# A change to a kernel

A Trainium2 kernel in raw Bass. Each change is traced through the code before it is run; then its result is given, and at the end why.

## The inputs

From the reference program:

~~~python
D_MODEL = 2048
BATCH = 1
SEQ = 256
DEPTH = 2
GRID_W = 64
CTX_LEN = 256
N_MIXERS = 2
N_ATTN = (DEPTH + N_MIXERS - 1) // N_MIXERS
N_CONV = DEPTH // N_MIXERS
DIFF_HEADS = 8
HEAD_DIM = 128
V_HEAD_DIM = 2 * HEAD_DIM
QK_WIDTH = DIFF_HEADS * 2 * HEAD_DIM
V_WIDTH = DIFF_HEADS * V_HEAD_DIM
QKV_WIDTH = 2 * QK_WIDTH + V_WIDTH
ROPE_THETA = 10000.0
Q_BLOCK = 128
CONV_W = 3
D_FF = 5632
N_MOD = 6
EPS = 1e-6
kernel_name = "hybrid_diffattn_shortconv_dit_trunk"
_drawn_inputs = setup_inputs
def setup_inputs(seed: int = 0) -> dict:
    key = jax.random.key(seed)
    ks = jax.random.split(key, 24)
    f32 = jnp.float32
    nrm = lambda k, shape, s: jax.random.normal(k, shape, f32) * s
    d = D_MODEL
    return {
        "x": nrm(ks[0], (BATCH, SEQ, d), 1.0),
        "c": nrm(ks[1], (BATCH, d), 1.0),
        "ctx": nrm(ks[2], (BATCH, CTX_LEN, d), 1.0),
        "c_ctx": nrm(ks[3], (d,), 1.0),
        "w_ada": nrm(ks[4], (DEPTH, d, N_MOD * d), 0.5 * d ** -0.5),
        "b_ada": nrm(ks[5], (DEPTH, N_MOD * d), 0.02),
        "attn_w_qkv": nrm(ks[6], (N_ATTN, d, QKV_WIDTH), d ** -0.5),
        "attn_w_o": nrm(ks[7], (N_ATTN, V_WIDTH, d), V_WIDTH ** -0.5),
        "attn_lambda_q1": nrm(ks[8], (N_ATTN, HEAD_DIM), 0.1),
        "attn_lambda_k1": nrm(ks[9], (N_ATTN, HEAD_DIM), 0.1),
        "attn_lambda_q2": nrm(ks[10], (N_ATTN, HEAD_DIM), 0.1),
        "attn_lambda_k2": nrm(ks[11], (N_ATTN, HEAD_DIM), 0.1),
        "attn_subln_gain": 1.0 + nrm(ks[12], (N_ATTN, V_HEAD_DIM), 0.02),
        "sconv_w_in": nrm(ks[13], (N_CONV, d, 3 * d), d ** -0.5),
        "sconv_conv": nrm(ks[14], (N_CONV, CONV_W, d), CONV_W ** -0.5),
        "sconv_w_out": nrm(ks[15], (N_CONV, d, d), d ** -0.5),
        "ffn_w_up": nrm(ks[16], (DEPTH, d, 2 * D_FF), d ** -0.5),
        "ffn_conv": nrm(ks[17], (DEPTH, CONV_W, 2 * D_FF), CONV_W ** -0.5),
        "ffn_w_down": nrm(ks[18], (DEPTH, D_FF, d), D_FF ** -0.5),
        "final_gain": 1.0 + nrm(ks[19], (d,), 0.02),
    }
def setup_inputs(seed=0):
    import zlib
    import numpy as np
    out = dict(_drawn_inputs(seed))
    spreads = {}
    factors = {'attn_lambda_q1': 5.025,
     'attn_lambda_k1': 6.644,
     'attn_lambda_q2': 5.146,
     'attn_lambda_k2': 4.212,
     'attn_subln_gain': 8.0,
     'final_gain': 2.919}
    for name, (base, spread) in spreads.items():
        noise = np.random.default_rng([zlib.crc32(name.encode()), seed]).standard_normal(out[name].shape)
        drawn = base * np.exp(spread * noise) if base else spread * noise
        out[name] = __import__('jax').numpy.asarray(drawn.astype(out[name].dtype))
    for name, factor in factors.items():
        out[name] = (out[name] * factor).astype(out[name].dtype)
    return out
~~~

## The kernel

This version passes the check below. Parts that the changes do not touch are left out, as marked.

~~~python
import concourse.bass as bass
from concourse import mybir
from contextlib import ExitStack
import math
F32 = mybir.dt.float32
F32R = mybir.dt.float32r
ACT = mybir.ActivationFunctionType
ALU = mybir.AluOpType
AX_X = mybir.AxisListType.X
P = 128
D = 2048
T = 256
KT = D // P
HEADS = 8
# ... lines 15 to 18 left out
HEAD_DIM = 128
SCALE = HEAD_DIM ** -0.5
# ... lines 21 to 31 left out
UNITS, SLABS = {}, {}
# ... lines 33 to 39 left out
SCONV = 246 + 3 * 88
VECS = 246 + 3 * 88 + 3 * 16 + 3 * 88
SH1, SC1, G1, SH2, SC2, G2 = (16 * n for n in range(6))
ADA_AT = {"k": 0, "v": 8, "up0": 16, "dn0": 20, "sin": 28, "up1": 36}
def down_tiles(k):
    return (4 * k, 4) if k < 8 else (32 + 3 * (k - 8), 3)
def program(nc, x, c, ctx_in, c_ctx, w_ada, b_ada, w_qkv, w_o, lq1, lk1, lq2, lk2, subln, w_in, conv_in,
# ... lines 47 to 54 left out
    with ExitStack() as scope:
        KB = 1024
# ... lines 57 to 59 left out
        at_res = at_u + 96 * KB
# ... lines 61 to 66 left out
        def at(name, shape, dt, offset):
            return nc.alloc_sbuf_tensor_at(name, shape, dt, offset=offset)
        def little(name, shape, dt=F32):
            n = 4
            for k in shape[1:]:
                n *= k
            n = (n + 31) // 32 * 32
            t = at(name, shape, dt, small[0])
            small[0] += n
            return t
        xs = at("xs", [P, KT, 2 * T], F32R, at_x)
        res = at("res", [P, KT, T], F32, at_res)
# ... lines 79 to 87 left out
        ctx_tok = at("ctx_tok", [P, 2, D], F32, at_u + 16 * KB)
        xn_l = at("xn_l", [P, KT, T], F32, at_res)
        xn_c = at("xn_c", [P, KT, T], F32, at_u + 32 * KB)
        start_ring = at("start_ring", [P, 4, 2, ADA_COLS], F32, at_u + 48 * KB)
        vec_rows = at("vec_rows", [P, 8, P], F32, at_hi)
        mod_rows = at("mod_rows", [2, 2, ADA_COLS], F32, at_hi + 4 * KB)
        squares = at("squares", [P, D], F32, at_lo)
        k_t = at("k_t", [P, 2 * HEADS, 2 * T], F32, at_u)
# ... lines 96 to 108 stand in the diff
        rope_sin = at("rope_sin", [P, T], F32, at_res + 5 * KB)
        act = at("act", [P, FT, 2 * T], F32R, at_u)
        z = at("z", [P, KT, 2 * T], F32R, at_u)
        y = at("y", [P, 2, T], F32, at_u + 88 * KB)
        part_a = at("part_a", [P, 2, T], F32, at_u + 90 * KB)
        part_b = at("part_b", [P, 2, T], F32, at_u + 92 * KB)
        part_c = at("part_c", [P, 2, T], F32, at_u + 94 * KB)
        out_tok = at("out_tok", [P, 2, D], F32, at_x)
        ident = little("ident", [P, P])
        ones = little("ones", [P, P])
        vec = little("vec", [P, VECS])
        cond = little("cond", [P, 2, KT])
        ctx_mod = little("ctx_mod", [P, 32])
        row_sum = little("row_sum", [P, 4])
        row_var = little("row_var", [P, 4])
        row_inv = little("row_inv", [P, 4])
        row_rstd = little("row_rstd", [P, 4])
        lam_prod = little("lam_prod", [P, 2])
# ... lines 127 to 137 stand in the diff
        assert small[0] <= nc.sbuf_usable_end, (small[0], nc.sbuf_usable_end)
        ps = scope.enter_context(nc.psum_tensor("ps", [P, 8, 512], F32))
        sem = lambda name: scope.enter_context(nc.semaphore(name))
        vecs_loaded, ident_loaded, x_loaded, ctx_loaded = sem("vecs_loaded"), sem("ident_loaded"), sem("x_loaded"), sem("ctx_loaded")
        rope_loaded = sem("rope_loaded")
        start_full = [sem(f"start_full{n}") for n in range(4)]
        start_used = sem("start_used")
        ones_made, vecs_turned, vecs_made, plus_one = sem("ones_made"), sem("vecs_turned"), sem("vecs_made"), sem("plus_one")
        cond_made, lam_multiplied, lam_summed, lam_exped, lam_part, lam_made = (
            sem("cond_made"), sem("lam_multiplied"), sem("lam_summed"), sem("lam_exped"), sem("lam_part"), sem("lam_made"))
        rows_squared, rows_var, rows_inv, rows_rstd, rows_normed = (
            sem("rows_squared"), sem("rows_var"), sem("rows_inv"), sem("rows_rstd"), sem("rows_normed"))
        xn_turned, xn_kept = sem("xn_turned"), sem("xn_kept")
        mod_copied, mod_turned, mod_made, h_made, h_hi = (
            sem("mod_copied"), sem("mod_turned"), sem("mod_made"), sem("h_made"), sem("h_hi"))
        raw_full = [sem(f"raw_full{n}") for n in range(RING)]
        hi_made, lo_made, w_used = sem("hi_made"), sem("lo_made"), sem("w_used")
        ada_full = [sem(f"ada_full{n}") for n in range(ADA_SLOTS_KV)]
        ada_step, ada_reduced, ada_added = sem("ada_step"), sem("ada_reduced"), sem("ada_added")
        a_copied, acc_read = sem("a_copied"), sem("acc_read")
        ctx_copied, ctx_read = sem("ctx_copied"), sem("ctx_read")
        xs_ready = sem("xs_ready")
        rot_made, rope_part, rope_done = sem("rot_made"), sem("rope_part"), sem("rope_done")
        taps_mid, taps_first, taps_done = sem("taps_mid"), sem("taps_first"), sem("taps_done")
        silu_made, gated, act_hi_made, act_made = sem("silu_made"), sem("gated"), sem("act_hi_made"), sem("act_made")
        gx_made, z_mul, z_hi_made, z_made = sem("gx_made"), sem("z_mul"), sem("z_hi_made"), sem("z_made")
# ... lines 164 to 171 stand in the diff
        o_var, o_inverted, o_root, o_normed, o_turned, o_gained, o_hi = (
            sem("o_var"), sem("o_inverted"), sem("o_root"), sem("o_normed"), sem("o_turned"), sem("o_gained"), sem("o_hi"))
        xt_turned, xt_kept, xt_loaded = sem("xt_turned"), sem("xt_kept"), sem("xt_loaded")
        fin_gained, fin_turned, fin_kept, fin_stored = sem("fin_gained"), sem("fin_turned"), sem("fin_kept"), sem("fin_stored")
        fin_scaled = [sem("fin_scaled0"), sem("fin_scaled1")]
        block = scope.enter_context(nc.Block())
        def wait(eng, s, n):
            if isinstance(n, int) and n <= 0:
                return
            eng.wait_ge(s, n)
        def loop(eng, n, body):
            body(0)
# ... lines 184 to 189 stand in the diff
                body(i, True)
            with eng.Fori(4, FT // 4) as i:
                body(i, False)
        @block.sync
        def _(sp):
            def first_modulation(g, back=0):
                for half, first in ((0, SC1 * P), (1, SH1 * P)):
                    for q in range(8):
                        n = 16 * g + (8 * half + q - 16 * back)
                        wait(sp, start_used, n - 3)
# ... lines 200 to 205 left out
            def load(quad, slot, w, tile, n_tiles, col):
                wait(sp, lo_made, 4 * quad + slot - 3)
# ... lines 208 to 263 left out
        def _(se):
# ... lines 265 to 283 left out
            for n, (loaded, tok) in enumerate(((x_loaded, x_tok), (ctx_loaded, ctx_tok))):
                se.wait_ge(loaded, 16)
                for t in range(2):
                    wait(se, rows_squared, 2 * n + t)
                    nc.scalar.activation(squares[:, :], tok[:, t, :], ACT.Square,
                                         accum_out=row_sum[:, 2 * n + t:2 * n + t + 1]).then_inc(rows_squared, 1)
            se.wait_ge(rows_inv, 1)
            nc.scalar.activation(row_rstd[:, :], row_inv[:, :], ACT.Sqrt).then_inc(rows_rstd, 1)
            def first_modulation(g):
# ... lines 293 to 300 left out
                for m, (xn, dst) in enumerate(((xn_l, xs), (xn_c, cs))):
                    table = ctx_mod if m else vec
                    for k in range(4):
                        last = nc.scalar.activation(
                            xn[:, bass.ds(4 * g + k, 1), :], xn[:, bass.ds(4 * g + k, 1), :], ACT.Identity,
                            scale=table[:, bass.ds(4 * g + (SC1 + k), 1)], bias=table[:, bass.ds(4 * g + (SH1 + k), 1)])
# ... lines 307 to 339 left out
            def res_point(k, phase, s, h, n_res, per_slab=4):
# ... lines 341 to 343 left out
                if k == 3:
                    se.wait_ge(res_made, s + (n_res + 1))
                    wait(se, sq_added, s + n_res)
                    nc.scalar.activation(part_c[:, :, :], res[:, bass.ds(2 * s, 2), :], ACT.Square).then_inc(sq_made, 1)
                    if phase == "dn1":
                        gained(s)
            def gained(s):
                wait(se, fin_turned, s)
                for m in range(2):
                    last = nc.scalar.activation(part_a[:, m, :], res[:, bass.ds(2 * s + m, 1), :], ACT.Copy,
                                                scale=vec[:, bass.ds(2 * s + (FGAIN + m), 1)])
                last.then_inc(fin_gained, 1)
            def keep_rows(s, h):
                se.wait_ge(fin_turned, s + 1)
                nc.scalar.activation(out_tok[:, :, bass.ds(2 * P * s, 2 * P)],
                                     ps[:, 4 + h, :].rearrange("p (t f) -> p t f", t=2), ACT.Copy).then_inc(fin_kept, 1)
            def norm_tail(n_norm, table):
                se.wait_ge(inv_made, n_norm + 1)
                nc.scalar.activation(part_c[:, 1, :], part_c[:, 0, :], ACT.Sqrt).then_inc(rstd_made, 1)
                def two(i):
                    for b, part in ((0, part_a), (1, part_b)):
                        n = 2 * i + b
                        se.wait_ge(xm_made, n + (8 * n_norm + 1))
                        for m in range(2):
                            last = nc.scalar.activation(part[:, m, :], part[:, m, :], ACT.Identity,
                                                        scale=vec[:, bass.ds(2 * n + (table + 16 + m), 1)],
                                                        bias=vec[:, bass.ds(2 * n + (table + m), 1)])
                        last.then_inc(xh_made, 1)
                        se.wait_ge(xh_made, n + (8 * n_norm + 1))
                        nc.scalar.activation(xs[:, bass.ds(2 * n, 2), 0:T], part[:, :, :], ACT.Copy).then_inc(xh_hi, 1)
                with se.Fori(0, 4) as i:
                    two(i)
            def up_copy(phase, j, which, h):
                wait(se, taps_done, 2 * j + (TAPS[phase] + which))
                copy_a(phase, 2 * j + which, 2 * h, y[:, :, :])
            def up_mid(phase, j, which, part):
                se.wait_ge(acc_read, 2 * j + (SLABS[phase] + which + 1))
                for m in range(2):
                    last = nc.scalar.activation(part[:, m, :], y[:, m, :], ACT.Copy,
                                                scale=vec[:, bass.ds(2 * j + tap_column(phase, which, m, 1), 1)])
# ... lines 384 to 387 left out
            def up_hi(phase, j):
                se.wait_ge(gated, j + (PAIRS[phase] + 1))
                nc.scalar.activation(act[:, bass.ds(2 * j, 2), 0:T], part_a[:, :, :], ACT.Copy).then_inc(act_hi_made, 1)
            def g_point(k, phase, j, h):
                if k == 2:
                    up_copy(phase, j, 0, h)
                if k == 3:
                    wait(se, act_made, j + PAIRS[phase])
                    up_mid(phase, j, 0, part_a)
            def v_up_point(k, phase, j, h):
                if k == 0:
                    up_silu(phase, j)
                if k == 2:
                    up_copy(phase, j, 1, h)
                if k == 3:
                    up_mid(phase, j, 1, part_b)
            first = lambda i, h: isinstance(i, int) and h == 0
            def k_pair(i):
                for h in range(2):
                    for k in range(4):
                        hi(2 * i + h, k)
                        if not first(i, h):
                            k_point(k, 2 * i + (h - 1), 1 - h)
            loop(se, 4, k_pair)
            def v_pair(i):
                for h in range(2):
                    for k in range(4):
                        hi(2 * i + (UNITS["v"] // 4 + h), k)
                        if first(i, h):
                            k_point(k, 7, 1)
# ... lines 418 to 423 stand in the diff
                        hi(2 * i + (UNITS["q"] // 4 + h), k)
                        if first(i, h):
# ... lines 426 to 464 stand in the diff
                    for b in range(2):
                        h = 2 * i + b
                        se.wait_ge(o_turned, h + 1)
                        wait(se, xs_ready, h + (8 - 1))
                        for m in range(2):
                            last = nc.scalar.activation(o_feat[:, b, m, :], ps[:, b, T * m:T * m + T], ACT.Copy, scale=gain_o[:, m:m + 1])
                        last.then_inc(o_gained, 1)
# ... lines 472 to 492 stand in the diff
                def four(i, ada):
                    for p in range(2):
                        for h in range(2):
                            for k in range(4):
# ... lines 497 to 520 left out
            def o_tail(k):
                res_point(k, "o", 7, 1, RES["o"])
                if k == 3:
                    se.wait_ge(ada_added, 12)
# ... lines 525 to 527 left out
            def sin_point(k, j, h, which):
                if which == 0:
                    if k == 2:
                        wait(se, gx_made, j)
                        copy_a("sin", 3 * j, 2 * h, part_a[:, :, :])
                elif which == 1:
                    if k == 2:
                        wait(se, taps_done, j + TAPS["sin"])
                        copy_a("sin", 3 * j + 1, 2 * h, y[:, :, :])
                    if k == 3:
                        se.wait_ge(gx_made, j + 1)
                        wait(se, z_mul, j)
                        for m in range(2):
                            last = nc.scalar.activation(part_b[:, m, :], y[:, m, :], ACT.Copy,
                                                        scale=vec[:, bass.ds(2 * j + (SCONV + 16 + m), 1)])
# ... lines 543 to 588 left out
        def _(ve):
# ... lines 590 to 647 left out
            def ada_chunk(j, q, sums=ada_sum, buffers=1):
# ... lines 649 to 654 left out
                for b in range(2):
# ... lines 656 to 660 left out
                    else:
                        ve.wait_ge(ada_step, 16 * j + t)
                        nc.vector.scalar_tensor_tensor(out=sums[:, :], in0=w, scalar=scalar, in1=sums[:, :],
                                                       op0=ALU.mult, op1=ALU.add).then_inc(ada_step, 1)
            def ada_add(j):
                ve.wait_ge(ada_reduced, j + 1)
                v = vec[:, bass.ds(4 * j + 4 * ADA_FIRST, 4)]
                nc.vector.tensor_tensor(v, v, ps[:, 6, 0:4], ALU.add).then_inc(ada_added, 1)
# ... lines 669 to 687 left out
            def add_b(n, bank, dst):
                ve.wait_ge(a_copied, n + 1)
                nc.vector.tensor_tensor(dst, dst, ps[:, bank:bank + 2, T:2 * T], ALU.add).then_inc(acc_read, 1)
            two = lambda t: t[:, :].unsqueeze(1).broadcast_to([P, 2, T])
            def rope(r, dst, n_slabs):
                if isinstance(r, int) and r == 0:
                    ve.wait_ge(rope_loaded, 32)
                ve.wait_ge(acc_read, n_slabs + 1)
                nc.vector.tensor_tensor(dst, y_qk[:, :, :], two(rope_cos), ALU.mult)
                ve.wait_ge(rot_made, r + 1)
                nc.vector.tensor_tensor(rot[:, :, :], rot[:, :, :], two(rope_sin), ALU.mult).then_inc(rope_part, 1)
                ve.wait_ge(rope_part, r + 1)
                nc.vector.tensor_tensor(dst, dst, rot[:, :, :], ALU.add).then_inc(rope_done, 1)
            def k_point(k, s, h):
                if k == 2:
                    kc = k_t[:, bass.ds(2 * s, 2), T:2 * T]
                    ve.wait_ge(ctx_copied, s + 1)
                    nc.vector.tensor_tensor(kc, kc, ps[:, 2:4, T:2 * T], ALU.add).then_inc(ctx_read, 1)
                    add_b(s, 4 * h, y_qk[:, :, :])
                if k == 3:
                    rope(s, k_t[:, bass.ds(2 * s, 2), 0:T], s)
            def v_point(k, s, h):
                if k == 2:
                    ve.wait_ge(a_copied, s + (SLABS["v"] + 1))
                    nc.vector.tensor_copy(v_rows[:, 2:4, bass.ds(s * SLAB, SLAB)], ps[:, 2:4, 0:SLAB]).then_inc(acc_read, 1)
            def q_point(k, s, h):
# ... lines 714 to 720 stand in the diff
                    add_b(n, 2 * h, y[:, :, :])
                    ve.wait_ge(acc_read, n + 1)
                    for m in range(2):
                        r_ = res[:, bass.ds(2 * s + m, 1), :]
                        last = nc.vector.scalar_tensor_tensor(out=r_, in0=y[:, m:m + 1, :], scalar=vec[:, bass.ds(2 * s + (gate + m), 1)],
                                                              in1=r_, op0=ALU.mult, op1=ALU.add)
                    last.then_inc(res_made, 1)
                if k == 3:
# ... lines 729 to 732 left out
                    else:
                        ve.wait_ge(sq_added, n)
                        nc.vector.tensor_tensor(part_b[:, :, :], part_b[:, :, :], part_c[:, :, :], ALU.add).then_inc(sq_added, 1)
            def norm_tail(n_norm):
                ve.wait_ge(sq_used, n_norm + 1)
                nc.vector.tensor_scalar(part_c[:, 1, :], ps[:, 7, 0:T], 1.0 / D, EPS, ALU.mult, ALU.add).then_inc(var_made, 1)
                ve.wait_ge(var_made, n_norm + 1)
                nc.vector.reciprocal(part_c[:, 0, :], part_c[:, 1, :]).then_inc(inv_made, 1)
# ... lines 741 to 743 left out
                def scaled(n, b):
                    nc.vector.tensor_tensor(parts[b][:, :, :], res[:, bass.ds(2 * n, 2), :], rstd, ALU.mult).then_inc(xm_made, 1)
# ... lines 746 to 782 left out
            def gate_pair(phase, j):
                n = j + PAIRS[phase]
                ve.wait_ge(silu_made, n + 1)
                ve.wait_ge(taps_done, 2 * j + (TAPS[phase] + 2))
                nc.vector.tensor_tensor(part_a[:, :, :], part_a[:, :, :], part_b[:, :, :], ALU.mult).then_inc(gated, 1)
            def low_pair(phase, j):
                ve.wait_ge(act_hi_made, j + (PAIRS[phase] + 1))
                nc.vector.tensor_tensor(act[:, bass.ds(2 * j, 2), T:2 * T], part_a[:, :, :], act[:, bass.ds(2 * j, 2), 0:T],
                                        ALU.subtract).then_inc(act_made, 1)
            first = lambda i, h: isinstance(i, int) and h == 0
            def k_pair(i):
                for h in range(2):
                    for k in range(4):
                        lo(2 * i + h, k)
                        if not first(i, h):
                            k_point(k, 2 * i + (h - 1), 1 - h)
                        ada_in_pair("k", i, h, k)
            loop(ve, 4, k_pair)
            def v_pair(i):
                for h in range(2):
                    for k in range(4):
                        lo(2 * i + (UNITS["v"] // 4 + h), k)
                        if first(i, h):
                            k_point(k, 7, 1)
                        else:
# ... lines 808 to 813 stand in the diff
                        lo(2 * i + (UNITS["q"] // 4 + h), k)
                        if first(i, h):
                            v_point(k, 7, 1)
                            if k == 3:
# ... lines 818 to 854 stand in the diff
                nc.vector.reciprocal(o_inv[:, :, :], o_sum[:, :, :]).then_inc(o_inverted, 1)
                ve.wait_ge(o_root, 1)
                ve.wait_ge(o_copied, 2 * HEADS)
                def scaled(h):
                    for t in range(2):
                        o = o_rows[:, t, bass.ds(T * h, T)]
                        last = nc.vector.tensor_scalar(o, o, o_rstd[:, t, bass.ds(h, 1)], None, ALU.mult)
                    last.then_inc(o_normed, 1)
# ... lines 863 to 873 left out
                low(7, 1)
            def o_pair(i):
                for h in range(2):
                    for k in range(4):
# ... lines 878 to 887 stand in the diff
                def four(i, ada):
                    for p in range(2):
                        for h in range(2):
                            for k in range(4):
# ... lines 892 to 995 left out
        def _(pe):
            mm = nc.tensor.matmul
# ... lines 998 to 1014 left out
            def mod_turn(n, b):
                pe.wait_ge(mod_copied, n + 1)
                wait(pe, mod_made, n - 1)
# ... lines 1018 to 1028 left out
            for n, tok in enumerate((x_tok, ctx_tok)):
                pe.wait_ge(rows_normed, 2 * n + 2)
                for i in range(8):
                    wait(pe, xn_kept, 8 * n + i - 1)
# ... lines 1033 to 1050 left out
            def ada_reduce(j, sums=ada_sum):
                pe.wait_ge(ada_step, 16 * j + 16)
                wait(pe, ada_added, j)
# ... lines 1054 to 1056 left out
            def ada_in_pair(phase, i, h, k):
                if h == 0 and k == 0 and not (isinstance(i, int) and phase == "k"):
                    ada_reduce(2 * i + (ADA_AT[phase] - 1), ada_sum_b)
                if h == 1 and k == 0:
                    ada_reduce(2 * i + ADA_AT[phase], ada_sum)
            def sum_squares(n_norm):
                pe.wait_ge(sq_added, 8 * (n_norm + 1))
                for m in range(2):
                    last = mm(ps[:, 7, 0:T], ones[:, :], part_b[:, m, :], start=(m == 0), stop=(m == 1))
                last.then_inc(sq_used, 1)
            first = lambda i, h: isinstance(i, int) and h == 0
            def k_pair(i):
                for h in range(2):
                    wait(pe, acc_read, 2 * i + (h - 1))
                    for k in range(4):
                        if first(i, h):
                            pe.wait_ge(xs_ready, 2 * (k + 1))
                        pe.wait_ge(lo_made, 8 * i + (4 * h + k + 1))
                        for src, bank in ((xs, 4 * h), (cs, 2)):
                            if src is cs and k == 0:
                                wait(pe, ctx_read, 2 * i + h)
# ... lines 1078 to 1085 left out
            def v_pair(i):
                for h in range(2):
                    if first(i, h):
                        pe.wait_ge(acc_read, SLABS["v"] - 1)
                        pe.wait_ge(ctx_read, SLABS["v"])
                    for k in range(4):
                        pe.wait_ge(lo_made, 8 * i + (UNITS["v"] + 4 * h + k + 1))
                        for src, bank in ((xs, 4 * h), (cs, 2)):
                            if src is cs and k == 0 and not first(i, h):
                                pe.wait_ge(acc_read, 2 * i + (SLABS["v"] + h))
                            for t in range(4):
                                for n in range(2):
                                    x_hi = src[:, 4 * k + t, P * n:P * n + P]
                                    x_lo = src[:, 4 * k + t, T + P * n:T + P * n + P]
                                    mm(ps[:, bank + n, 0:SLAB], x_hi, w_hi[:, k, t, :], start=(k == 0 and t == 0), stop=False)
                                    mm(ps[:, bank + n, 0:SLAB], x_hi, w_lo[:, k, t, :], start=False, stop=False)
                                    last = mm(ps[:, bank + n, 0:SLAB], x_lo, w_hi[:, k, t, :], start=False, stop=(k == 3 and t == 3))
# ... lines 1103 to 1159 stand in the diff
                    for k in range(2):
                        for t in range(2):
# ... lines 1162 to 1168 stand in the diff
                        pe.wait_ge(acc_read, 2 * i + (SLABS[phase] + h - 1))
                    if first(i, h - 1):
                        pe.wait_ge(acc_read, SLABS[phase])
                    for k in range(4):
# ... lines 1173 to 1178 stand in the diff
                    pe.wait_ge(o_gained, 8)
            loop(pe, 4, lambda i: narrow("o", i, xs, ready=all_heads))
            def up(phase, n_ready, n_norm):
                sum_squares(n_norm)
                def four(i, ada):
                    for p in range(2):
                        for h in range(2):
                            g = 2 * p + h
                            if first(i, g) or first(i, g - 1):
                                pe.wait_ge(acc_read, SLABS[phase])
                            else:
                                pe.wait_ge(acc_read, 4 * i + (SLABS[phase] + g - 1))
# ... lines 1191 to 1197 left out
            def turn_rows(s, h):
                pe.wait_ge(fin_gained, s + 1)
                wait(pe, fin_kept, s - 1)
# ... lines 1201 to 1204 left out
            def down(phase, ada):
                def pair(i):
                    for h in range(2):
                        if first(i, h) or first(i, h - 1):
                            pe.wait_ge(acc_read, SLABS[phase] + h - 1)
                        else:
                            pe.wait_ge(acc_read, 2 * i + (SLABS[phase] + h - 1))
# ... lines 1212 to 1226 left out
            def sin_six(i):
                for n in range(6):
                    if first(i, n) or first(i, n - 1):
                        pe.wait_ge(acc_read, SLABS["sin"])
# ... lines 1231 to 1294 left out
~~~

## The check

Each version is built for the chip and then run in the instruction-level simulator with its race detector on. The run must end, and the outputs must be finite and agree with the reference within bounds. A version can fail by a data race, a semaphore race, a deadlock, NaN or inf, wrong values, a read of memory that it has not written, or a refusal by the build. The simulator fills memory that was never written with NaN and refuses most reads of bytes that still belong to an earlier tile.

## Change 1, to the kernel above

~~~diff
--- before.py
+++ after.py
@@ -96,13 +96,12 @@
         v_rows = at("v_rows", [P, 4, D], F32, at_u + 32 * KB)
         cs = at("cs", [P, KT, 2 * T], F32R, at_u + 64 * KB)
         attn = at_u + 64 * KB
-        probs = at("probs", [P, 4, 512], F32, attn)
-        a_t = at("a_t", [P, 2, 512], F32, attn + 8 * KB)
-        q_head = at("q_head", [P, 2, T], F32, attn + 12 * KB)
-        o_square = at("o_square", [P, T], F32, attn + 14 * KB)
-        q_t = at("q_t", [P, 2 * HEADS, T], F32, attn + 16 * KB)
-        o_rows = at("o_rows", [P, 2, D], F32, at_res)
-        o_feat = at("o_feat", [P, 2, 2, T], F32, attn)
+        probs = at("probs", [P, 2, 512], F32, attn)
+        a_t = at("a_t", [P, 2, 512], F32, attn + 4 * KB)
+        q_head = at("q_head", [P, 2, 2, T], F32, attn + 8 * KB)
+        o_square = at("o_square", [P, T], F32, attn + 12 * KB)
+        o_feat = at("o_feat", [P, 2, 2, T], F32, attn + 12 * KB)
+        o_rows = at("o_rows", [P, 2, D], F32, attn + 16 * KB)
         y_qk = at("y_qk", [P, 2, T], F32, at_res)
         rot = at("rot", [P, 2, T], F32, at_res + 2 * KB)
         rope_cos = at("rope_cos", [P, T], F32, at_res + 4 * KB)
@@ -127,11 +126,11 @@
         lam_exp = little("lam_exp", [P, 2])
         neg_lam = little("neg_lam", [P, 1])
         gain_o = little("gain_o", [P, 2])
-        s_max = little("s_max", [P, 4])
-        s_neg = little("s_neg", [P, 4])
-        s_sum = little("s_sum", [P, 4])
-        s_inv = little("s_inv", [P, 4])
-        s_lam = little("s_lam", [P, 2])
+        s_max = little("s_max", [P, 2])
+        s_neg = little("s_neg", [P, 2])
+        s_sum = little("s_sum", [P, 2])
+        s_inv = little("s_inv", [P, 2])
+        s_lam = little("s_lam", [P, 1])
         o_sum = little("o_sum", [P, 2, HEADS])
         o_inv = little("o_inv", [P, 2, HEADS])
         o_rstd = little("o_rstd", [P, 2, HEADS])
@@ -164,8 +163,7 @@
         res_made, sq_made, sq_added, sq_used = sem("res_made"), sem("sq_made"), sem("sq_added"), sem("sq_used")
         var_made, inv_made, rstd_made, xm_made, xh_made, xh_hi = (
             sem("var_made"), sem("inv_made"), sem("rstd_made"), sem("xm_made"), sem("xh_made"), sem("xh_hi"))
-        qh_made, scores_made, max_made, neg_made, exp_done = (
-            sem("qh_made"), sem("scores_made"), sem("max_made"), sem("neg_made"), sem("exp_done"))
+        scores_made, max_made, neg_made, exp_done = sem("scores_made"), sem("max_made"), sem("neg_made"), sem("exp_done")
         sum_inv, lam_scaled, p1_scaled, a_made = sem("sum_inv"), sem("lam_scaled"), sem("p1_scaled"), sem("a_made")
         at_made, at_copied, o_made, o_copied, o_squared = (
             sem("at_made"), sem("at_copied"), sem("o_made"), sem("o_copied"), sem("o_squared"))
@@ -184,6 +182,11 @@
             if n > 1:
                 with eng.Fori(1, n) as i:
                     body(i)
+        def q_loop(eng, body):
+            body(0)
+            body(1)
+            with eng.Fori(2, 4) as i:
+                body(i)
         def up_loop(eng, body):
             body(0, True)
             with eng.Fori(1, 4) as i:
@@ -418,6 +421,38 @@
                         else:
                             v_point(k, 2 * i + (h - 1), 1 - h)
             loop(se, 4, v_pair)
+            def exponentials(h, t):
+                n = 2 * h + t
+                se.wait_ge(neg_made, n + 1)
+                wait(se, at_made, n)
+                for b in range(2):
+                    nc.scalar.activation(probs[:, b, :], ps[:, 4 + b, :], ACT.Exp, scale=SCALE, bias=s_neg[:, b:b + 1],
+                                         accum_out=s_sum[:, b:b + 1]).then_inc(exp_done, 1)
+            def keep_a(h, t):
+                n = 2 * h + t
+                se.wait_ge(at_made, n + 1)
+                wait(se, o_made, n - 1)
+                nc.scalar.activation(a_t[:, t, :], ps[:, 6, :], ACT.Copy).then_inc(at_copied, 1)
+            def square_o(h):
+                for t in range(2):
+                    n = 2 * h + t
+                    se.wait_ge(o_copied, n + 1)
+                    wait(se, o_squared, n)
+                    nc.scalar.activation(o_square[:, :], o_rows[:, t, bass.ds(T * h, T)], ACT.Square,
+                                         accum_out=o_sum[:, t, bass.ds(h, 1)]).then_inc(o_squared, 1)
+            def attention_point(k, h):
+                at = lambda m: not isinstance(h, int) or 0 <= h + m < HEADS
+                if k == 0:
+                    if at(-1):
+                        exponentials(h + (-1), 1)
+                    if at(-2):
+                        square_o(h + (-2))
+                if k == 1 and at(-1):
+                    keep_a(h + (-1), 1)
+                if k == 2 and at(0):
+                    exponentials(h, 0)
+                if k == 3 and at(0):
+                    keep_a(h, 0)
             def q_pair(i):
                 for h in range(2):
                     for k in range(4):
@@ -426,39 +461,9 @@
                             v_point(k, 7, 1)
                         else:
                             q_point(k, 2 * i + (h - 1), 1 - h)
-            loop(se, 4, q_pair)
-            def attention():
-                def take_q(h):
-                    wait(se, scores_made, 4 * h)
-                    nc.scalar.activation(q_head[:, :, :], q_t[:, bass.ds(2 * h, 2), :], ACT.Copy).then_inc(qh_made, 1)
-                def square_o(h):
-                    for t in range(2):
-                        se.wait_ge(o_copied, 2 * h + (t + 1))
-                        wait(se, o_squared, 2 * h + t)
-                        nc.scalar.activation(o_square[:, :], o_rows[:, t, bass.ds(T * h, T)], ACT.Square,
-                                             accum_out=o_sum[:, t, bass.ds(h, 1)]).then_inc(o_squared, 1)
-                def head(h, at_start, at_end):
-                    se.wait_ge(neg_made, h + 1)
-                    for n in range(4):
-                        if n % 2 == 0:
-                            wait(se, at_made, 2 * h + (n // 2 - 1))
-                        nc.scalar.activation(probs[:, n, :], ps[:, n, :], ACT.Exp, scale=SCALE, bias=s_neg[:, n:n + 1],
-                                             accum_out=s_sum[:, n:n + 1]).then_inc(exp_done, 1)
-                    if not at_end:
-                        take_q(h + 1)
-                    if not at_start:
-                        square_o(h + (-1))
-                    for t in range(2):
-                        se.wait_ge(at_made, 2 * h + (t + 1))
-                        wait(se, o_made, 2 * h + (t - 1))
-                        nc.scalar.activation(a_t[:, t, :], ps[:, 4 + t, :], ACT.Copy).then_inc(at_copied, 1)
-                se.wait_ge(rope_done, 16)
-                take_q(0)
-                head(0, True, False)
-                with se.Fori(1, HEADS - 1) as h:
-                    head(h, False, False)
-                head(HEADS - 1, False, True)
-                square_o(HEADS - 1)
+                        attention_point(k, 2 * i + (h - 2))
+            q_loop(se, q_pair)
+            def heads_to_features():
                 se.wait_ge(o_inverted, 1)
                 nc.scalar.activation(o_rstd[:, :, :], o_inv[:, :, :], ACT.Sqrt).then_inc(o_root, 1)
                 def gain(i):
@@ -472,21 +477,26 @@
                         se.wait_ge(o_gained, h + 1)
                         nc.scalar.activation(xs[:, bass.ds(2 * h, 2), 0:T], o_feat[:, b, :, :], ACT.Copy).then_inc(o_hi, 1)
                 loop(se, 4, gain)
-                def keep_x(i):
-                    for b in range(2):
-                        n = 2 * i + b
-                        se.wait_ge(xt_turned, n + 1)
-                        nc.scalar.activation(res[:, bass.ds(2 * n, 2), :], ps[:, 4 + b, :].rearrange("p (k t) -> p k t", k=2), ACT.Copy).then_inc(xt_kept, 1)
-                loop(se, 4, keep_x)
+            def keep_x(i):
+                for b in range(2):
+                    n = 2 * i + b
+                    se.wait_ge(xt_turned, n + 1)
+                    nc.scalar.activation(res[:, bass.ds(2 * n, 2), :], ps[:, 4 + b, :].rearrange("p (k t) -> p k t", k=2), ACT.Copy).then_inc(xt_kept, 1)
             def o_pair(i):
                 for h in range(2):
                     for k in range(4):
                         hi(2 * i + (UNITS["o"] // 4 + h), k)
                         if first(i, h):
                             q_point(k, 7, 1)
+                            attention_point(k, 6)
                             if k == 3:
-                                attention()
+                                for r in (7, 8, 9):
+                                    for n in range(4):
+                                        attention_point(n, r)
+                                heads_to_features()
                         else:
+                            if first(i, h - 1) and k == 1:
+                                loop(se, 4, keep_x)
                             res_point(k, "o", 2 * i + (h - 1), 1 - h, RES["o"])
             loop(se, 4, o_pair)
             def up(phase, tail):
@@ -714,7 +724,7 @@
                 if k == 2:
                     add_b(s + SLABS["q"], 2 * h, y_qk[:, :, :])
                 if k == 3:
-                    rope(s + 8, q_t[:, bass.ds(2 * s, 2), :], s + SLABS["q"])
+                    rope(s + 8, q_head[:, h, :, :], s + SLABS["q"])
             def res_point(k, phase, s, h, gate):
                 if k == 2:
                     n = s + SLABS[phase]
@@ -808,6 +818,40 @@
                             v_point(k, 2 * i + (h - 1), 1 - h)
                         ada_in_pair("v", i, h, k)
             loop(ve, 4, v_pair)
+            def row_max(h, t):
+                n = 2 * h + t
+                ve.wait_ge(scores_made, 2 * n + 2)
+                nc.vector.reduce_max(s_max[:, :], ps[:, 4:6, :], AX_X).then_inc(max_made, 1)
+                ve.wait_ge(max_made, n + 1)
+                nc.vector.tensor_scalar(s_neg[:, :], s_max[:, :], -SCALE, None, ALU.mult).then_inc(neg_made, 1)
+            def combine(h, t):
+                n = 2 * h + t
+                ve.wait_ge(exp_done, 2 * n + 2)
+                nc.vector.reciprocal(s_inv[:, :], s_sum[:, :]).then_inc(sum_inv, 1)
+                ve.wait_ge(sum_inv, n + 1)
+                nc.vector.tensor_scalar(s_lam[:, :], s_inv[:, 1:2], neg_lam[:, 0:1], None, ALU.mult).then_inc(lam_scaled, 1)
+                ve.wait_ge(lam_scaled, n + 1)
+                nc.vector.tensor_scalar(probs[:, 1, :], probs[:, 1, :], s_lam[:, 0:1], None, ALU.mult).then_inc(p1_scaled, 1)
+                ve.wait_ge(p1_scaled, n + 1)
+                nc.vector.scalar_tensor_tensor(out=probs[:, 0, :], in0=probs[:, 0, :], scalar=s_inv[:, 0:1],
+                                               in1=probs[:, 1, :], op0=ALU.mult, op1=ALU.add).then_inc(a_made, 1)
+            def keep_o(h, t):
+                ve.wait_ge(o_made, 2 * h + (t + 1))
+                nc.vector.tensor_copy(o_rows[:, t, bass.ds(T * h, T)], ps[:, 7, 0:T]).then_inc(o_copied, 1)
+            def attention_point(k, h):
+                at = lambda m: not isinstance(h, int) or 0 <= h + m < HEADS
+                if k == 0 and at(-1):
+                    row_max(h + (-1), 1)
+                if k == 1 and at(-1):
+                    combine(h + (-1), 1)
+                    keep_o(h + (-1), 0)
+                if k == 2 and at(0):
+                    row_max(h, 0)
+                if k == 3:
+                    if at(0):
+                        combine(h, 0)
+                    if at(-1):
+                        keep_o(h + (-1), 1)
             def q_pair(i):
                 for h in range(2):
                     for k in range(4):
@@ -818,37 +862,10 @@
                                 ada_add(ADA_AT["up0"] - 1)
                         else:
                             q_point(k, 2 * i + (h - 1), 1 - h)
-            loop(ve, 4, q_pair)
-            def attention():
-                def keep_o(h):
-                    for t in range(2):
-                        ve.wait_ge(o_made, 2 * h + (t + 1))
-                        nc.vector.tensor_copy(o_rows[:, t, bass.ds(T * h, T)], ps[:, 6 + t, 0:T]).then_inc(o_copied, 1)
-                def head(h, at_start):
-                    ve.wait_ge(scores_made, 4 * h + 4)
-                    nc.vector.reduce_max(s_max[:, :], ps[:, 0:4, :], AX_X).then_inc(max_made, 1)
-                    ve.wait_ge(max_made, h + 1)
-                    nc.vector.tensor_scalar(s_neg[:, :], s_max[:, :], -SCALE, None, ALU.mult).then_inc(neg_made, 1)
-                    if not at_start:
-                        keep_o(h + (-1))
-                    ve.wait_ge(exp_done, 4 * h + 4)
-                    nc.vector.reciprocal(s_inv[:, :], s_sum[:, :]).then_inc(sum_inv, 1)
-                    ve.wait_ge(sum_inv, h + 1)
-                    nc.vector.tensor_scalar(s_lam[:, :], s_inv[:, :].rearrange("p (t i) -> p i t", i=2)[:, 1, :], neg_lam[:, 0:1], None, ALU.mult
-                                            ).then_inc(lam_scaled, 1)
-                    ve.wait_ge(lam_scaled, h + 1)
-                    for t in range(2):
-                        last = nc.vector.tensor_scalar(probs[:, 2 * t + 1, :], probs[:, 2 * t + 1, :], s_lam[:, t:t + 1], None, ALU.mult)
-                    last.then_inc(p1_scaled, 1)
-                    ve.wait_ge(p1_scaled, h + 1)
-                    for t in range(2):
-                        nc.vector.scalar_tensor_tensor(out=probs[:, 2 * t, :], in0=probs[:, 2 * t, :], scalar=s_inv[:, 2 * t:2 * t + 1],
-                                                       in1=probs[:, 2 * t + 1, :], op0=ALU.mult, op1=ALU.add).then_inc(a_made, 1)
-                ve.wait_ge(lam_made, 1)
-                head(0, True)
-                with ve.Fori(1, HEADS) as h:
-                    head(h, False)
-                keep_o(HEADS - 1)
+                        attention_point(k, 2 * i + (h - 2))
+            ve.wait_ge(lam_made, 1)
+            q_loop(ve, q_pair)
+            def heads_to_features():
                 ve.wait_ge(o_squared, 2 * HEADS)
                 nc.vector.tensor_scalar(o_sum[:, :, :], o_sum[:, :, :], 1.0 / T, EPS, ALU.mult, ALU.add).then_inc(o_var, 1)
                 ve.wait_ge(o_var, 1)
@@ -878,10 +895,15 @@
                         lo(2 * i + (UNITS["o"] // 4 + h), k)
                         if first(i, h):
                             q_point(k, 7, 1)
+                            attention_point(k, 6)
                             if k == 3:
-                                attention()
+                                for r in (7, 8, 9):
+                                    for n in range(4):
+                                        attention_point(n, r)
+                                heads_to_features()
+                        else:
+                            if first(i, h - 1) and k == 2:
                                 ve.wait_ge(xt_kept, 8)
-                        else:
                             res_point(k, "o", 2 * i + (h - 1), 1 - h, B0 + G1)
             loop(ve, 4, o_pair)
             def up(phase, tail):
@@ -1103,57 +1125,70 @@
                         last.then_inc(w_used, 1)
                         ada_in_pair("v", i, h, k)
             loop(pe, 4, v_pair)
+            def scores(h, t, parity):
+                n = 2 * h + t
+                if t == 0:
+                    pe.wait_ge(rope_done, h + 9)
+                wait(pe, exp_done, 2 * n)
+                for b in range(2):
+                    mm(ps[:, 4 + b, :], q_head[:, parity, b, P * t:P * t + P], k_t[:, bass.ds(2 * h + b, 1), :],
+                       start=True, stop=True).then_inc(scores_made, 1)
+            def turn_a(h, t):
+                n = 2 * h + t
+                pe.wait_ge(a_made, n + 1)
+                wait(pe, at_copied, n)
+                for k in range(4):
+                    last = nc.tensor.transpose(ps[:, 6, P * k:P * k + P], probs[:, 0, P * k:P * k + P], ident[:, :])
+                last.then_inc(at_made, 1)
+            def weigh(h, t):
+                n = 2 * h + t
+                pe.wait_ge(at_copied, n + 1)
+                wait(pe, o_copied, n)
+                for k in range(4):
+                    last = mm(ps[:, 7, 0:T], a_t[:, t, P * k:P * k + P], v_rows[:, k, bass.ds(T * h, T)],
+                              start=(k == 0), stop=(k == 3))
+                last.then_inc(o_made, 1)
+            def attention_point(k, h, parity):
+                at = lambda m: not isinstance(h, int) or 0 <= h + m < HEADS
+                if k == 0:
+                    if at(-1):
+                        turn_a(h + (-1), 1)
+                    if at(0):
+                        scores(h, 0, parity)
+                if k == 1 and at(-1):
+                    weigh(h + (-1), 1)
+                if k == 2 and at(0):
+                    turn_a(h, 0)
+                    scores(h, 1, parity)
+                if k == 3 and at(0):
+                    weigh(h, 0)
             def q_pair(i):
                 for h in range(2):
                     if first(i, h):
                         pe.wait_ge(acc_read, SLABS["q"] - 1)
                     elif first(i, h - 1):
                         pe.wait_ge(acc_read, SLABS["q"])
+                        pe.wait_ge(ada_added, ADA_AT["up0"])
                     else:
                         pe.wait_ge(acc_read, 2 * i + (SLABS["q"] + h - 1))
                     for k in range(4):
                         unit(2 * i + (UNITS["q"] // 4 + h), k, 2 * h, xs, 4 * k, 4, k == 0, k == 3)
                         if first(i, h) and k == 0:
                             ada_reduce(ADA_AT["up0"] - 1, ada_sum_b)
-            loop(pe, 4, q_pair)
-            def attention():
-                def scores(h):
-                    pe.wait_ge(qh_made, h + 1)
-                    for n in range(4):
-                        wait(pe, exp_done, 4 * h + (n - 3))
-                        mm(ps[:, n, :], q_head[:, n % 2, P * (n // 2):P * (n // 2) + P],
-                           k_t[:, bass.ds(2 * h + n % 2, 1), :], start=True, stop=True).then_inc(scores_made, 1)
-                def weigh(h):
+                        attention_point(k, 2 * i + (h - 2), h)
+            q_loop(pe, q_pair)
+            for r in (6, 7, 8):
+                for k in range(4):
+                    attention_point(k, r, r % 2)
+            for h in range(HEADS):
+                pe.wait_ge(o_normed, h + 1)
+                wait(pe, o_gained, h - 1)
+                for m in range(2):
                     for t in range(2):
-                        pe.wait_ge(a_made, 2 * h + (t + 1))
-                        wait(pe, at_copied, 2 * h + (t - 1))
-                        for k in range(4):
-                            last = nc.tensor.transpose(ps[:, 4 + t, P * k:P * k + P], probs[:, 2 * t, P * k:P * k + P], ident[:, :])
-                        last.then_inc(at_made, 1)
-                    for t in range(2):
-                        pe.wait_ge(at_copied, 2 * h + (t + 1))
-                        wait(pe, o_copied, 2 * h + (t - 1))
-                        for k in range(4):
-                            last = mm(ps[:, 6 + t, 0:T], a_t[:, t, P * k:P * k + P],
-                                      v_rows[:, k, bass.ds(T * h, T)], start=(k == 0), stop=(k == 3))
-                        last.then_inc(o_made, 1)
-                pe.wait_ge(rope_done, 16)
-                pe.wait_ge(acc_read, SLABS["o"])
-                scores(0)
-                scores(1)
-                weigh(0)
-                with pe.Fori(1, HEADS - 1) as h:
-                    scores(h + 1)
-                    weigh(h)
-                weigh(HEADS - 1)
-                for h in range(HEADS):
-                    pe.wait_ge(o_normed, h + 1)
-                    wait(pe, o_gained, h - 1)
-                    for m in range(2):
-                        for t in range(2):
-                            last = nc.tensor.transpose(ps[:, h % 2, T * m + P * t:T * m + P * t + P],
-                                                       o_rows[:, t, T * h + P * m:T * h + P * m + P], ident[:, :])
-                    last.then_inc(o_turned, 1)
+                        last = nc.tensor.transpose(ps[:, h % 2, T * m + P * t:T * m + P * t + P],
+                                                   o_rows[:, t, T * h + P * m:T * h + P * m + P], ident[:, :])
+                last.then_inc(o_turned, 1)
+            def turn_x():
                 pe.wait_ge(xt_loaded, 16)
                 for n in range(8):
                     wait(pe, xt_kept, n - 1)
@@ -1162,7 +1197,6 @@
                             last = nc.tensor.transpose(ps[:, 4 + n % 2, T * k + P * t:T * k + P * t + P],
                                                        x_tok[:, t, P * (2 * n + k):P * (2 * n + k) + P], ident[:, :])
                     last.then_inc(xt_turned, 1)
-            attention()
             def narrow(phase, i, src, n_ready=None, squares_at=None, ready=None):
                 for h in range(2):
                     if not first(i, h) and not first(i, h - 1):
@@ -1173,6 +1207,8 @@
                         if first(i, h) and ready:
                             ready(k)
                         unit(2 * i + (UNITS[phase] // 4 + h), k, 2 * h, src, 4 * k, 4, k == 0, k == 3)
+                    if phase == "o" and first(i, h):
+                        turn_x()
             def all_heads(k):
                 pe.wait_ge(xs_ready, 8 + 2 * (k + 1))
                 if k == 0:
~~~

### Trace

1. The hunks, in order.
- Buffers: `probs` shrinks to 4 KiB, `a_t` and `q_head` move (`q_head` becomes two parities), `o_square` and `o_feat` share attn+12 KiB, `o_rows` moves from at_res to attn+16 KiB, and `q_t` goes.
- Small tiles: `s_max`, `s_neg`, `s_sum`, `s_inv`, `s_lam` are halved.
- Semaphores: `qh_made` goes.
- `q_loop` is new: `body(0)`, `body(1)`, then `Fori(2, 4)`.
- ScalarE: per-(h,t) attention steps on banks 4 to 7 sit in the q units. `keep_x` moves to o unit 1.
- VectorE: rope writes `q_head[:, h]`. `row_max`, `combine`, `keep_o` are spread over k. The `xt_kept` wait moves.
- PE: `scores` uses banks 4 and 5, `turn_a` bank 6, `weigh` bank 7. An `ada_added` wait is new. `turn_x` follows o unit 0.

2. Space. attn spans 32 KiB of old `cs`: probs 0-4, a_t 4-8, q_head 2·2·256·4 = 4 KiB at 8-12, o_feat 12-16, o_rows 2·2048·4 = 16 KiB at 16-32. All of it fits. `y` and the parts (at_u+88 to 96 KiB) overlap `o_rows` (80-96). Their first o-phase use follows the PE transposes of `o_rows`, which precede o unit 0 on the PE queue. `o_square` under `o_feat` is closed by `ve.wait_ge(o_squared, 2 * HEADS)`, which stands before `o_normed`.

3. `q_head` reuse: rope for slab u-1 runs in unit u at k=3 and writes parity (u-1)%2, last read by scores of head u-3. VectorE has by then run `row_max(u-3, 1)` at k=0, with `ve.wait_ge(scores_made, 2 * n + 2)`. That closes the reuse, provided the units call `q_point` as intended.

4. Intended wait order in a middle unit u, head h=u-2.
- PE k=0 `turn_a(h-1,1)` needs `combine(h-1,1)` from VectorE k=1. That needs the exponentials from ScalarE k=0, which need `row_max` from VectorE k=0.
- PE k=2 `turn_a(h,0)` needs VectorE k=3 `combine(h,0)`, which needs only lo and rope of the same unit.
- `weigh(h,0)` needs `keep_o(h-1,1)` at VectorE k=3, which needs `weigh(h-1,1)` at PE k=1.

No cycle appears in the intended schedule.

5. Now the first trips by hand, with `first = lambda i, h: isinstance(i, int) and h == 0`, as ScalarE, VectorE and PE all print it. Under the old `loop`, the only integer i was 0, the later ones being loop registers. `q_loop` also calls `body(1)` with a Python integer. Is `first(1, 0)` true? It is: 1 is an int and h is 0. No hunk alters `first`.

6. Trip i=1, h=0 (unit 2). VectorE takes the branch `v_point(k, 7, 1)` instead of `q_point(k, 1, 1)`. At k=2 that runs `ve.wait_ge(a_copied, s + (SLABS["v"] + 1))` with s=7. The count was reached in unit 0. It then copies `ps[:, 2:4, 0:SLAB]` into `v_rows[:, 2:4, ...]`. Banks 2 and 3 now hold q unit 1, since `unit(..., 2 * h, ...)` gives bank 2 for h=1.

7. Does anything else order that read after unit 1's last matmuls? The proper path was `add_b`, waiting for a new `a_copied` value that ScalarE gives after the finished unit, and it is gone. Before the read, VectorE has done lo for unit 2, k=0..2. The bodies of `hi` and `lo` are left out; each slot k is refilled once per unit, so what they need is the previous unit's use of slots 0 to 2. Unit 1's k=3 matmuls, which also write banks 2 and 3, are covered by none of these. `attention_point(k, 0)` on VectorE does nothing before k=2, where `row_max` comes after the copy. So a PE write and a VectorE read of banks 2 and 3 are unordered. The Trainium skill's PSUM page states that two engines in one bank and quadrant at once raise a collision, with no arbitration.

8. ScalarE in the same unit also takes `v_point(k, 7, 1)`. Its body is left out. The v matmuls put slab 7 of the latent rows in banks 4 and 5 (`(xs, 4 * h)`, h=1), so that copy would read there for a wait already met. Meanwhile PE's `scores(0, 0)` at k=0 of unit 2 writes `ps[:, 4 + b, :]`. This is a second likely conflict, resting partly on unseen lines.

9. PE in unit 2: `pe.wait_ge(acc_read, SLABS["q"] - 1)` replaces the wait that guarded slab 0's read of banks 0 and 1. An indirect order through lo of unit 1, k=3 may still hold there. `ada_reduce(ADA_AT["up0"] - 1, ada_sum_b)` repeats, and VectorE repeats `ada_add(15)`, so part of `vec` would be added twice.

10. Further on, would the run end? Slab 1 is never roped: `rope_done` is 8 + 1 = 9 after slab 0. In unit 3, k=0, PE `scores(1, 0)` does `pe.wait_ge(rope_done, h + 9)`, that is 10. VectorE in unit 3 has `row_max(1, 0)` at k=2, needing `scores_made` 6, before the rope at k=3. PE has made 4. Each needs the other first, so the run cannot end. Even beyond it, `rope` for slab 2 wants `rot_made` 11, while the skipped slab leaves at most 10.

11. The moved `keep_x`: `first(0, 0)` at h=1 and k=1 on ScalarE precedes the `xt_kept` wait at k=2 on VectorE, and PE's `turn_x` follows o unit 0. The `loop` there has only integer 0, so this part closes. The reload of `x_tok` stands in left-out lines.

12. Weighing: the `body(1)` integer makes unit 2 repeat the first-trip branch on three engines. Two faults follow. The unordered VectorE read of banks 2 and 3 in unit 2 comes earlier and holds whatever the timing for a detector that works by ordering. The deadlock in unit 3 is certain but comes later. The forecast is a data race reported first, with a deadlock as the main alternative.

Verdict before the run: it fails with a data race (chance of passing: 3 in 100).

### Result

The version failed with a data race.

~~~text
PsumBankConflict: PSUM bank conflict (core 0): DVE READ(ps) and the earlier PE WRITE(ps) both use PSUM bank 2, partitions 0-31, and nothing orders them: the earlier instruction is PE instruction #2983 and engine DVE is only synchronized with PE instructions through #2969.
Prior Instruction I-11769 :  PE Matmult out=[dt.float32@ps_set+1024:[[4096, 128], [1, 256]]] in=[dt.float32r@xs_49_set+7680:[[8192, 128], [1, 256]], dt.float32r@w_lo_53_set+3840:[[4096, 128], [1, 128]]] start_tensor_calc=False stop_tensor_calc=True tile_size=(128, 128) tile_position=(0, 0) 
Current Instruction I-5806 : DVE TensorCopy wait:S[a_copied]>=16 out=[dt.float32@v_rows_67_set+5888:[[8192, 128], [2048, 2], [1, 256]]] in=[dt.float32@ps_set+1024:[[4096, 128], [512, 2], [1, 256]]]  update:S[acc_read]++1
~~~

## Trying a fix

Steps 5 to 7 found it: `body(1)` makes `first(1, 0)` true. The DVE TensorCopy into `v_rows` is the repeated `v_point(k, 7, 1)`, `a_copied` >= 16 is its stale wait, and PE #2983 lies beyond #2969. All three `first` lambdas must also require `i == 0`.

~~~diff
--- before.py
+++ after.py
@@ -405,5 +405,5 @@
                 if k == 3:
                     up_mid(phase, j, 1, part_b)
-            first = lambda i, h: isinstance(i, int) and h == 0
+            first = lambda i, h: isinstance(i, int) and i == 0 and h == 0
             def k_pair(i):
                 for h in range(2):
@@ -800,5 +800,5 @@
                 nc.vector.tensor_tensor(act[:, bass.ds(2 * j, 2), T:2 * T], part_a[:, :, :], act[:, bass.ds(2 * j, 2), 0:T],
                                         ALU.subtract).then_inc(act_made, 1)
-            first = lambda i, h: isinstance(i, int) and h == 0
+            first = lambda i, h: isinstance(i, int) and i == 0 and h == 0
             def k_pair(i):
                 for h in range(2):
@@ -1087,5 +1087,5 @@
                     last = mm(ps[:, 7, 0:T], ones[:, :], part_b[:, m, :], start=(m == 0), stop=(m == 1))
                 last.then_inc(sq_used, 1)
-            first = lambda i, h: isinstance(i, int) and h == 0
+            first = lambda i, h: isinstance(i, int) and i == 0 and h == 0
             def k_pair(i):
                 for h in range(2):
~~~

Unit 2 now calls `q_point(k, 1, 1)`, so slab 1 is roped before `scores(1, 0)` waits for `rope_done` 10, and `ada_add(15)` runs once. Unit 3 takes the ordinary `acc_read` wait. `i == 0` is never tested on a register. No buffer or count is added, and the schedule of step 4 closes. The remaining risk is the left-out reload of `x_tok` and the left-out ScalarE `q_point`; a pass is more likely than not. Chance of passing: 72 in 100.

The patched version passed the check.

The pass confirms the three `first` hunks together as a cure: unit 2 takes `q_point` again, nothing of the change is given up and no order is added. It was not run on a chip, and no hunk was tested alone. "All three `first` lambdas must also require `i == 0`" is too strong: a test inside each `q_pair` would also serve. The risks that the forecast named rested on left-out lines.

## Why change 1 failed

The rule that decides this comes from the code: `first` is true for any Python integer i when h is 0. `loop` passes only `body(0)` as an integer, and that protected these lines before the change; `q_loop` adds another.

A chip would be harmed too. The Trainium skill's PSUM page says that overlapping accesses to one bank and quadrant are not arbitrated, and even without overlap the copy puts q data into slab 7 of `v_rows`.

The trace in hindsight. The forecast of a data race was right. Steps 5 and 6 decided it, and step 7 named the reported pair.

Step 4 is false in "needs only lo and rope of the same unit": `combine` also waits for `exp_done` at `2 * n + 2`, hence for ScalarE's exponentials and `row_max`. The verdict does not rest on it. Step 1 is loose in "banks 4 to 7" for ScalarE: its printed attention steps read banks 4 to 6, and bank 7 is read by VectorE's `keep_o`.

Step 7's account of `lo` rested on left-out lines; the limit in the message agrees with it. Step 8 partly guessed ScalarE's `v_point`, and step 10's `rot_made` bound rests on increments that are not printed.

The deadlock of step 10 recounts (`rope_done` 9 against 10, `scores_made` 4 against 6), but no run reached it. The patched version lacks it, since slab 1 is roped in unit 2.

To carry over. When a change peels a further loop trip with a Python integer, evaluate every first-trip test such as `isinstance(i, int)` for the new integer on each engine, and follow which waits and reads that trip then takes.
